# A change to a kernel

A Trainium2 kernel in raw Bass. Each change is traced through the code before it is run; then its result is given, and at the end why.

## The inputs

From the reference program:

~~~python
D_MODEL = 1024
BATCH = 1
SEQ = 128
DEPTH = 2
DEC_BATCH = 1
DEC_SEQ = 512
PAST_LEN = 128
GRID_W = 64
Q_BLOCK = 128
ROPE_THETA = 10000.0
DIFF_HEADS = 4
DIFF_HEAD_DIM = 64
DIFF_V_DIM = 2 * DIFF_HEAD_DIM
DIFF_QK_WIDTH = DIFF_HEADS * 2 * DIFF_HEAD_DIM
DIFF_WIDTH = DIFF_HEADS * DIFF_V_DIM
GQA_HEADS = 8
GQA_KV_HEADS = 2
GQA_HEAD_DIM = 64
GQA_GROUP = GQA_HEADS // GQA_KV_HEADS
GQA_WIDTH = GQA_HEADS * GQA_HEAD_DIM
GQA_KV_WIDTH = GQA_KV_HEADS * GQA_HEAD_DIM
FOURIER_GROUPS = 4
FOURIER_GROUP_DIM = 128
FOURIER_WIDTH = FOURIER_GROUPS * FOURIER_GROUP_DIM
N_BRANCH = 3
BRANCH_WIDTH = 512
IN_SIZES = (DIFF_QK_WIDTH, DIFF_QK_WIDTH, DIFF_WIDTH, GQA_WIDTH, GQA_KV_WIDTH, GQA_KV_WIDTH,
            FOURIER_WIDTH, N_BRANCH * D_MODEL)
IN_COLS = sum(IN_SIZES)
PEER_HEADS = 8
PEER_KEYS = 128
PEER_EXPERTS = PEER_KEYS * PEER_KEYS
PEER_QUERY_DIM = 128
PEER_HALF = PEER_QUERY_DIM // 2
PEER_TOPK = 16
PEER_CHUNK = 128
DEEPNORM_ALPHA = (2 * DEPTH) ** 0.25
def setup_inputs(seed: int = 0) -> dict:
    key = jax.random.key(seed)
    ks = jax.random.split(key, 24)
    def nrm(k, shape, scale):
        return jax.random.normal(k, shape, jnp.float32) * scale
    d = D_MODEL
    return {
        'x_prompt': nrm(ks[0], (BATCH, SEQ, d), 1.0),
        'x_sample': nrm(ks[1], (DEC_BATCH, DEC_SEQ, d), 1.0),
        'cache_diff_k': nrm(ks[2], (DEC_BATCH, DEPTH, PAST_LEN, DIFF_HEADS, 2 * DIFF_HEAD_DIM), 1.0),
        'cache_diff_v': nrm(ks[3], (DEC_BATCH, DEPTH, PAST_LEN, DIFF_HEADS, DIFF_V_DIM), 1.0),
        'cache_gqa_k': nrm(ks[4], (DEC_BATCH, DEPTH, PAST_LEN, GQA_KV_HEADS, GQA_HEAD_DIM), 1.0),
        'cache_gqa_v': nrm(ks[5], (DEC_BATCH, DEPTH, PAST_LEN, GQA_KV_HEADS, GQA_HEAD_DIM), 1.0),
        'c': nrm(ks[6], (DEC_BATCH, d), 1.0),
        'c_ctx': nrm(ks[7], (d,), 1.0),
        'w_mod': nrm(ks[8], (DEPTH, d, 6 * d), 0.5 * d ** -0.5),
        'b_mod': nrm(ks[9], (DEPTH, 6 * d), 0.01),
        'w_in': nrm(ks[10], (DEPTH, d, IN_COLS), d ** -0.5),
        'diff_lam': nrm(ks[11], (DEPTH, 4, DIFF_HEAD_DIM), 0.1),
        'diff_norm_g': 1.0 + nrm(ks[12], (DEPTH, DIFF_V_DIM), 0.01),
        'q_norm_g': 1.0 + nrm(ks[13], (DEPTH, GQA_HEAD_DIM), 0.01),
        'k_norm_g': 1.0 + nrm(ks[14], (DEPTH, GQA_HEAD_DIM), 0.01),
        'w_branch': nrm(ks[15], (DEPTH, N_BRANCH, BRANCH_WIDTH, d), DEEPNORM_BETA * BRANCH_WIDTH ** -0.5),
        'w_out': nrm(ks[16], (DEPTH, d, d), DEEPNORM_BETA * d ** -0.5),
        'ln_g': 1.0 + nrm(ks[17], (DEPTH, 2, d), 0.01),
        'ln_b': nrm(ks[18], (DEPTH, 2, d), 0.01),
        'peer_wq': nrm(ks[19], (DEPTH, d, PEER_HEADS * PEER_QUERY_DIM), d ** -0.5),
        'peer_subkeys': nrm(ks[20], (DEPTH, PEER_HEADS, 2, PEER_KEYS, PEER_HALF), PEER_HALF ** -0.5),
        'peer_u': nrm(ks[21], (DEPTH, PEER_EXPERTS, d), d ** -0.5),
        'peer_v': nrm(ks[22], (DEPTH, PEER_EXPERTS, d), DEEPNORM_BETA),
    }
def setup_inputs(seed=0):
    import zlib
    import numpy as np
    out = dict(_drawn_inputs(seed))
    spreads = {}
    factors = {'cache_diff_k': 7.599,
     'cache_diff_v': 7.265,
     'cache_gqa_k': 8.0,
     'cache_gqa_v': 8.0,
     'b_mod': 3.993,
     'diff_lam': 8.0,
     'diff_norm_g': 8.0,
     'q_norm_g': 8.0,
     'k_norm_g': 5.68}
    for name, (base, spread) in spreads.items():
        noise = np.random.default_rng([zlib.crc32(name.encode()), seed]).standard_normal(out[name].shape)
        drawn = base * np.exp(spread * noise) if base else spread * noise
        out[name] = __import__('jax').numpy.asarray(drawn.astype(out[name].dtype))
    for name, factor in factors.items():
        out[name] = (out[name] * factor).astype(out[name].dtype)
    return out
~~~

## The kernel

This version passes the check below. Parts that the changes do not touch are left out, as marked.

~~~python
from contextlib import ExitStack
from dataclasses import dataclass
import concourse.bass as bass
from concourse import mybir
from concourse.alu_op_type import AluOpType as ALU
F32 = mybir.dt.float32
F32R = mybir.dt.float32r
U32 = mybir.dt.uint32
BF16 = mybir.dt.bfloat16
ACT = mybir.ActivationFunctionType
AX = mybir.AxisListType
P = 128
D = 1024
KC = D // P
LAYERS = 2
NT = 5
T = NT * P
TILES = ((0, 1, 2), (3, 4))
FIRST = (0, 3)
COLS = (3 * P, 2 * P)
# ... lines 21 to 27 left out
RING = 4
SLOT = 2048
# ... lines 30 to 36 left out
MERGE_A, OUT_A = 37, 55
MERGE_B, WQA, MERGE_B2, OUT_B, SUB, WQB, PEER = 59, 62, 66, 81, 85, 86, 90
NB = KEYS // 2
PER_LAYER = PEER + 2 * NB
def merge_slot(group, n):
    if group == 0:
        return MERGE_A + n
    return MERGE_B + n if n < HALF else MERGE_B2 + n - HALF
def out_slot(group, k):
    return (OUT_A, OUT_B)[group] + k
POSITION = [n % RING for n in range(MERGE_A)] \
# ... lines 48 to 50 left out
FILLS = [POSITION.count(p) for p in range(RING + 1)]
# ... lines 52 to 64 left out
PAIR_STEPS = N_UNIT // 2
TILE_PAIRS = UNITS // 2
N_T = 3 * TILE_PAIRS + 6 * (PAIR_STEPS - TILE_PAIRS)
# ... lines 68 to 75 stand in the diff
NS = 2
ND = NT - NS
TD = ND * P
D0 = NS * P
# ... lines 80 to 89 left out
PHASES = 2 * NS
GB = 8
PER_TURN = 16
TURNS = P // PER_TURN
# ... lines 94 to 114 left out
    return 0 if t in TILES[0] else 1
def out_step(group, k):
    return (0, 4 * len(TILES[0]))[group] + len(TILES[group]) * k
# ... lines 118 to 124 stand in the diff
            return ctx.enter_context(nc.semaphore(name))
        slab_floats = 53200
        slab_at = -(-nc.sbuf_base // 32) * 32
        ctx.enter_context(nc.sbuf_tensor("slab", [P, slab_floats], F32))
        def at(name, shape, offset, dt=F32):
# ... lines 130 to 139 left out
        sidx, _ = at("sidx", [NS, P], row_at, U32)
        sgate, _ = at("sgate", [NS, P], row_at + NS * P)
# ... lines 142 to 159 left out
        ring, o = at("ring", [RING, SLOT], o)
        ht_at = o
        hT, o = at("hT", [KC, T], o)
# ... lines 163 to 166 left out
        ring_lo, _ = at("ring_lo", [RING, SLOT], ring_at, F32R)
        hT_lo, _ = at("hT_lo", [KC, T], ht_at, F32R)
        h_hi = [at("h_hi_a", [KC, COLS[0]], x_at, F32R)[0], at("h_hi_b", [KC, COLS[1]], x_at + KC * COLS[0], F32R)[0]]
        def of_group(name, chunks, offset, dt=F32):
# ... lines 171 to 193 left out
        ring_4, _ = at("ring_4", [SLOT], ck_at + SLOT)
        ring_4_lo, _ = at("ring_4_lo", [SLOT], ck_at + SLOT, F32R)
        rot, _ = at("rot", [4, 1024], tmp_at)
        in_hi = [at("in_hi0", [SLOT], f_at, F32R)[0],
                 at("in_hi1", [SLOT], tmp_at + 4224, F32R)[0]]
# ... lines 199 to 203 left out
        mhi = [at("mhi0", [SLOT], z_at + 3 * D, F32R)[0], at("mhi1", [SLOT], ck_at, F32R)[0]]
# ... lines 205 to 252 left out
        qT2_a, _ = at("qT2_a", [8, COLS[0]], k_at)
# ... lines 254 to 274 left out
        set_a = Picked(work_a, pairs_a, whole_a, cand16_a, sif16_a, sv_a, si_a, sif_a, idx_a, pv_a, pi_a, pif_a, pw_a, pm_a)
        set_c = Picked(work_a, pairs_a, whole_a, cand16_a, sif16_a, sv_a, si_a, sif_a, idx, pv_a, pi_a, pif_a, pw_a, pm_a)
        set_b = Picked(work, pairs, whole, cand16, sif16, sv, si, sif, idx, pv, pi, pif, pw, pm)
# ... lines 278 to 291 left out
        hT_hi, o = at("hT_hi", [KC, TD], q2_at, F32R)
# ... lines 293 to 298 left out
        ring_hi[1], o = at("ring_hi1", [SLOT], score_at, F32R)
# ... lines 300 to 324 left out
        slot_full = [sem(f"slot_full{i}") for i in range(RING + 1)]
# ... lines 326 to 374 left out
        h_hi_ready = sem("h_hi_ready")
        h_lo_ready = sem("h_lo_ready")
# ... lines 377 to 382 stand in the diff
        mT_hi_ready = sem("mT_hi_ready")
        mT_lo_ready = sem("mT_lo_ready")
        mg_full = sem("mg_full")
        sg_ready = sem("sg_ready")
        mg_done = sem("mg_done")
        out_full = sem("out_full")
# ... lines 389 to 408 left out
        hhi_ready = sem("hhi_ready")
# ... lines 410 to 430 left out
        def wait_slot(eng, l, n, extra=0):
            p = POSITION[n]
            eng.wait_ge(slot_full[p], 16 * (l * FILLS[p] + POSITION[:n].count(p) + 1 + extra))
# ... lines 434 to 438 left out
        for g in range(2):
            merges = []
            for n in range(6):
                done = 24 * g + 4 * n
                merges += [(mg_full, N_MG, done + 2), (mg_full, N_MG, done + 4), (mg_full, N_MG, done + 4)]
            outs = [(out_full, N_OUT, out_step(g, k + 1)) for k in range(4)]
            if g == 0:
                last_use += merges + outs
            else:
                last_use += merges[:HALF] + [(q_full, N_Q, 4 + k + 1) for k in range(4)] + merges[HALF:] + outs
# ... lines 449 to 461 left out
        def split_slot(group, g):
            return out_slot(group, g - 12) if g >= 12 else merge_slot(group, 3 * (g // 2) + 2 * (g % 2))
        def slot_at(n):
            return ring_4[:, :] if POSITION[n] == RING else ring[:, POSITION[n], :]
        def slot_lo_at(n):
            return ring_4_lo[:, :] if POSITION[n] == RING else ring_lo[:, POSITION[n], :]
        @block.sync
        def _(sp):
            def load(l, n):
# ... lines 471 to 478 stand in the diff
                    elif RING not in POSITION[:n] and POSITION[n] == RING:
                        sp.wait_ge(o_full, layer_at(l, N_UNIT, N_UNIT))
                    else:
# ... lines 482 to 493 stand in the diff
                                 ).then_inc(g_loaded[u], 16)
                sp.wait_ge(g_stored[0], layer_at(l, 16 * ND, 16 * ND))
                sp.wait_ge(g_early, 16 * (l + 1))
                load_g(0, 0)
                load_g(1, 1)
                sp.wait_ge(h_full, layer_at(l, 2 * NB, 2))
                sp.wait_ge(g_stored[1], layer_at(l, 16 * ND, 16 * ND))
                load(l, PEER + RING)
                with sp.Fori(0, NB // 2 - 2) as i:
                    for u in range(4):
                        b2 = u // 2
                        if u % 2 == 0:
                            sp.wait_ge(h_full, l * (2 * NB) + i * 4 + 2 * (b2 + 2))
                        else:
                            sp.wait_ge(v_full, l * NB + i * 2 + (b2 + 1))
                        sp.dma_start(ring[:, (RING + 1 + u) % RING, :],
                                     weights[bass.ds(l * PER_LAYER + i * 4 + (PEER + RING + 1 + u), 1)]
                                     .rearrange("o p f -> (o p) f")
                                     ).then_inc(slot_full[(RING + 1 + u) % RING], 16)
                        if u % 2 == 0:
                            sp.wait_ge(weighed, l * NB + i * 2 + (b2 + 1))
                            load_g(i * 2 + (2 + b2), b2)
                for s in range(2 * NB - 3, 2 * NB):
                    old = s - RING
                    if old % 2:
                        sp.wait_ge(h_full, layer_at(l, 2 * NB, 2 * ((old + 1) // 2 + 1)))
                    else:
                        sp.wait_ge(v_full, layer_at(l, NB, old // 2))
                    load(l, PEER + s)
                    if s < 2 * NB - 1:
                        b = s - (2 * NB - 3) + NB - 2
                        sp.wait_ge(weighed, layer_at(l, NB, b - 1))
                        load_g(b, b % 2)
            sp.wait_ge(layer_done, LAYERS)
            sp.dma_start(y.rearrange("t p d -> p t d"), x[:, :, :]).then_inc(y_stored, 16)
            sp.wait_ge(y_stored, 16)
        @block.gpsimd
        def _(pool):
# ... lines 532 to 534 left out
            for l in range(LAYERS):
# ... lines 536 to 542 left out
                pool.dma_start(one(x_wait).rearrange("o t p d -> p (o t) d"), x[:, :, :]).then_inc(x_away, 16)
                for k in range(N_IN):
                    p = POSITION[IN_SLOT[k]]
# ... lines 546 to 548 left out
                pool.wait_ge(blk_ready, layer_at(l, N_BLK, 2))
                pool.dma_start(one(new_gk).rearrange("o p n -> (o p) n"), zk[:, 0, :]).then_inc(kv_stored, 16)
                pool.wait_ge(z_ready, layer_at(l, N_Z, 5 * 9))
# ... lines 552 to 571 stand in the diff
                    if n == GB // 2:
                        pool.wait_ge(g_stored[1], layer_at(l, 16 * ND, 16 * ND))
                    if n >= GB:
# ... lines 575 to 580 left out
                for phase in range(PHASES):
                    if phase % 2 == 0:
                        pool.wait_ge(sidx_ready, layer_at(l, NS, phase // 2 + 1))
# ... lines 584 to 591 left out
        def _(pe):
# ... lines 593 to 599 left out
            with pe.Fori(0, LAYERS) as l:
                def three(out, a_hi, a_lo, b_hi, b_lo, first, final):
                    mm(out, a_hi, b_hi, start=first, stop=False)
                    mm(out, a_hi, b_lo, start=False, stop=False)
                    return mm(out, a_lo, b_hi, start=False, stop=final)
# ... lines 605 to 623 left out
                def ln_turn(part, src, tiles, first=0):
                    for t in tiles:
                        pe.wait_ge(xn_ready, layer_at(l, 10, 5 * part + t + 1))
                        for h in range(2):
# ... lines 628 to 633 left out
                            for c in range(4):
                                last = turn(bank(ln_bank(part, t, h), c * P, c * P + P),
                                            src[:, t - first, (4 * h + c) * P:(4 * h + c + 1) * P])
# ... lines 637 to 646 left out
                def project(k):
                    pe.wait_ge(in_lo_ready, layer_at(l, N_IN, k + 1))
                    w_hi = in_hi[k % 2][:, :].rearrange("p (k n) -> p k n", k=KC)
                    w_lo = ring_lo[:, POSITION[IN_SLOT[k]], :].rearrange("p (k n) -> p k n", k=KC)
# ... lines 651 to 816 left out
                def merge(group, j):
                    pos, half, dc = j // 8, j % 8 // 4, j % 4
                    n = BRANCHES[pos]
                    slot = merge_slot(group, 6 * pos + 3 * half + 1)
                    wb = slot_at(slot).rearrange("p (c n) -> p c n", c=4)
# ... lines 822 to 829 stand in the diff
                        pe.wait_ge(out_done, layer_at(l, N_OUT, out_step(0, 4) - 3 + j))
                    elif group and j < 6:
                        pe.wait_ge(mg_done, layer_at(l, N_MG, 24 + j - 3))
                    elif j >= 2:
                        pe.wait_ge(mg_done, layer_at(l, N_MG, 24 * group + j - 1))
# ... lines 835 to 842 left out
                    group_sum(y_part, wb[:, :, dc * P:dc * P + P], src).then_inc(mg_full, 1)
                def group_sum(out, a, b):
                    return group(out, [(a[:, c, :], b[:, c, :]) for c in range(4)])
                def project_out(grp):
                    pe.wait_ge(mg_done, layer_at(l, N_MG, 24 * grp + 23))
                    tiles = TILES[grp]
                    for k in range(4):
                        pe.wait_ge(olo_ready, layer_at(l, N_OLO, 4 * grp + k + 1))
                        w_hi = mhi[k % 2][:, :].rearrange("p (c n) -> p c n", c=KC)
                        w_lo = slot_lo_at(out_slot(grp, k)).rearrange("p (c n) -> p c n", c=KC)
                        for t in tiles:
                            i = t - tiles[0]
                            j = len(tiles) * k + i
                            if j >= 4:
                                pe.wait_ge(out_done, layer_at(l, N_OUT, out_step(grp, 0) + j - 3))
# ... lines 858 to 863 left out
                            last.then_inc(out_full, 1)
                def score_tile(t):
                    pe.wait_ge(qcur2_ready, l * len(TILES[1]) + t - TILES[1][0] + 1)
                    pe.wait_ge(score_ready, l * NT + t)
                    keys = ring[:, POSITION[SUB], 0:1024].rearrange("p (h n) -> p h n", h=HEADS)
# ... lines 869 to 874 left out
                def score_early(t):
                    if t:
                        pe.wait_ge(score_ready, layer_at(l, NT, t))
                    for h in range(HEADS):
                        for p in range(2):
                            r = slice(64 * p, 64 * p + 64)
                            last = mm(PS[:, 2048 + 1024 * p + h * P:2048 + 1024 * p + h * P + P],
                                      qT2_a[r, h, t * P:t * P + P], keys_a[r, h, :], start=True, stop=True)
                    last.then_inc(sc_full, 1)
                def queries(slot, j0, toks):
                    size = toks.stop - toks.start
                    for k in range(4):
# ... lines 887 to 891 left out
                        for n in range(2):
                            last = group(bank(b, c0 + n * size, c0 + n * size + size),
                                         [(w[:, c, n * P:n * P + P], hT[:, c, toks]) for c in range(KC)])
                        last.then_inc(q_full, 1)
                def tokens_first(t):
                    if t:
                        pe.wait_ge(htok_ready, layer_at(l, 2 * NS, 2 * t))
                    for h in range(2):
                        for c in range(4):
                            last = turn(bank(2 + h, c * P, c * P + P), hT[:, 4 * h + c, t * P:t * P + P])
# ... lines 902 to 912 left out
                for j in range(24):
                    merge(1, j)
                    if j == 3:
# ... lines 916 to 919 left out
                        pe.wait_ge(mg_done, layer_at(l, N_MG, 24 + 4))
# ... lines 921 to 1011 left out
        def _(act):
# ... lines 1013 to 1018 left out
            with act.Fori(0, LAYERS) as l:
# ... lines 1020 to 1042 left out
                def in_slot_hi(k):
                    if k < N_IN:
                        wait_slot(act, l, IN_SLOT[k])
                        nc.scalar.copy(in_hi[k % 2][:, :], ring[:, POSITION[IN_SLOT[k]], :]).then_inc(in_hi_ready, 1)
# ... lines 1047 to 1051 left out
                for t in range(NT):
# ... lines 1053 to 1058 left out
                    nc.scalar.copy(of_tile(h_hi, t), hT[:, :, t * P:t * P + P]).then_inc(h_hi_ready, 1)
                    if t == 2:
                        in_slot_hi(1)
                def project(k):
                    for t in range(NT):
# ... lines 1064 to 1069 left out
                        elif k == 2:
# ... lines 1071 to 1126 left out
                dft_out1(0)
                for k in range(1, 5):
                    dft_out1(k)
# ... lines 1130 to 1138 stand in the diff
                    act.wait_ge(mx_ready, layer_at(l, N_UNIT, g + 1))
                    s0 = 1536 * (g % 2)
                    for m in range(2):
# ... lines 1142 to 1144 left out
                def probs_out(g, m):
# ... lines 1146 to 1149 left out
                    for part in range(1 if t == 0 else 2):
# ... lines 1151 to 1153 left out
                        elif (part == 0) == fifth_first:
# ... lines 1155 to 1161 left out
                for d in range(0, N_UNIT, 2):
# ... lines 1163 to 1165 left out
                    if d == 8:
                        slot_hi(0, 0)
# ... lines 1168 to 1172 left out
                def merged_hi(group, c):
                    act.wait_ge(mg_done, layer_at(l, N_MG, 24 * group + 16 + c + 1))
# ... lines 1175 to 1179 left out
                def sigmoids(group, j):
                    act.wait_ge(mg_full, layer_at(l, N_MG, 24 * group + j + 1))
# ... lines 1182 to 1188 stand in the diff
                def restore(group):
                    for t in TILES[group]:
                        act.dma_start(x_mix[:, t, :], x_wait[bass.ds(l, 1), t].rearrange("o p d -> p (o d)")).then_inc(x_back[t], 16)
                    merged_hi(group, 7)
                    for g in (14, 15):
                        act.wait_ge(out_full, layer_at(l, N_OUT, out_step(group, g - 13)))
                        slot_hi(group, g)
                def queries_out(dst, j):
                    act.wait_ge(q_full, layer_at(l, N_Q, (j | 1 if j < 4 else j) + 1))
                    k = 2 * (j % 4)
                    size = dst.shape[2]
                    b, c0 = query_at(j, size)
                    nc.scalar.copy(dst[:, k:k + 2, :], bank(b, c0, c0 + 2 * size).rearrange("p (h n) -> p h n", h=2)
                                   ).then_inc(q_ready, 1)
                def expand_indices(t, b):
                    act.wait_ge(sif_ready, l * NT + t + 1)
                    nc.scalar.copy(b.sif16[:, :, :, :], b.sif[:, :, :].unsqueeze(3).broadcast_to([P, 16, TOPK, TOPK])
                                   ).then_inc(sif16_ready, 1)
                def exp_best(t, b):
                    act.wait_ge(best_ready, l * NT + t + 1)
                    A(b.pw[:, :, :], b.pv[:, :, :], ACT.Exp).then_inc(exp_ready, 1)
                slot_hi(0, 1)
                for j in range(24):
# ... lines 1212 to 1222 left out
                        rows_out(1)
                    sigmoids(0, j)
# ... lines 1225 to 1236 stand in the diff
                for j in range(24):
                    sigmoids(1, j)
                    if j == 1:
                        modulate(1, (0, 1))
                    if j == 3:
# ... lines 1242 to 1252 stand in the diff
                    if j in (8, 12):
                        t = (j - 8) // 4
                        for h in range(2):
                            act.wait_ge(htok_full, layer_at(l, 2 * NS, 2 * t + h + 1))
                            nc.scalar.copy(hT[:, 4 * h:4 * h + 4, t * P:t * P + P],
                                           bank(2 + h).rearrange("p (c n) -> p c n", c=4)).then_inc(htok_ready, 1)
                    if j == 13:
                        expand_indices(1, set_a)
                    if j == 16:
                        exp_best(1, set_a)
                restore(1)
                root(9, 4, 3)
# ... lines 1265 to 1270 stand in the diff
                def query_tile(t):
                    act.wait_ge(sc_full, l * NT + t)
# ... lines 1273 to 1275 left out
                def split_hi(s, n):
                    act.wait_ge(slot_full[s], 16 * (l * FILLS[s] + n + (POSITION[:PEER].count(s) + 1)))
                    nc.scalar.copy(ring_hi[s][:, :], ring[:, s, :]).then_inc(hi_ready, 1)
# ... lines 1279 to 1293 stand in the diff
                        def gate_quad(i, q):
                            act.wait_ge(oh_ready, l * N_QUAD + t * QUADS + i * 4 + (q + 1))
# ... lines 1296 to 1300 left out
                        def quad_out(i, u):
                            act.wait_ge(quad_full, l * N_QUAD + t * QUADS + i * 4 + (16 * half + u + 1))
                            nc.scalar.copy(st[:, :, bass.ds(i * 16 + 4 * u, 4)],
                                           bank(4 + u).rearrange("p (t j) -> p j t", t=4)).then_inc(quad_ready, 1)
                        if half == 0:
                            gate_quad(0, 0)
                            gate_quad(0, 1)
                        with act.Fori(0, 4 - half) as i:
                            for u in range(4):
                                gate_quad(i, 16 * half + u + 2)
                                quad_out(i, u)
                        if half:
# ... lines 1313 to 1316 left out
                        act.wait_ge(quad_ready, l * N_QUAD + t * QUADS + 16 * (half + 1))
                        parts = ((0, EARLY), (EARLY, NB)) if final and half == 1 else ((0, NB),)
                        for b0, b1 in parts:
                            act.dma_start(
                                gate_matrix.rearrange("b p (g n) -> p b g n", g=2 * ND)[:, b0:b1, bass.ds(t * 2 + half, 1), :]
                                .rearrange("p b g n -> p b (g n)"),
# ... lines 1323 to 1328 stand in the diff
                    expand_tile(t)
                expand_tile(ND - 1, final=True)
# ... lines 1331 to 1342 left out
                def picked_gelu(s):
                    act.wait_ge(picked_ready, layer_at(l, NS, s + 1))
                    A(weight[:, :], picked[:, :], ACT.Gelu).then_inc(picked_act, 1)
                def block_of(i, u):
                    b = i * 2 + u
                    gelu(b)
                    split_hi((3 + 2 * u) % RING, i + (3 + 2 * u) // RING)
                    weight_hi(b, u)
                    split_hi((4 + 2 * u) % RING, i + (4 + 2 * u) // RING)
                act.wait_ge(g_stored[0], layer_at(l, 16 * ND, 16 * ND))
                split_hi(2, 0)
                gelu(0, False)
                split_hi(3, 0)
                weight_hi(0, 0)
                split_hi(0, 1)
                block_of(0, 1)
                for phase in range(PHASES):
                    first, final = phase * TURNS, phase * TURNS + TURNS
                    with act.Fori(max(first, 1), min(final, NB // 2 - 1)) as i:
# ... lines 1362 to 1366 left out
                split_hi(3, NB // 2 - 1)
# ... lines 1368 to 1372 left out
        def _(dve):
# ... lines 1374 to 1385 left out
            with dve.Fori(0, LAYERS) as l:
# ... lines 1387 to 1405 left out
                def h_low(t):
                    ts = slice(t * P, t * P + P)
                    dve.wait_ge(h_hi_ready, layer_at(l, NT, t + 1))
                    tt(hT_lo[:, :, ts], hT[:, :, ts], of_tile(h_hi, t).bitcast(F32), ALU.subtract).then_inc(h_lo_ready, 1)
# ... lines 1410 to 1440 left out
                for t in range(NT):
                    dve.wait_ge(xT_full, layer_at(l, N_XT, 2 * t + 2))
                    for c in range(4):
                        k = 4 + c
                        s = 0 if t == 0 else 1
                        last = ts_(hT[:, k, t * P:t * P + P], bank(4 + (2 * t + 1) % 4, c * P, c * P + P),
# ... lines 1447 to 1498 left out
                mod_add(5)
                dve.wait_ge(kv_stored, 64 * (l + 1))
# ... lines 1501 to 1507 stand in the diff
                    dve.wait_ge(s_full, layer_at(l, N_UNIT, g + 1))
                    s0 = 1536 * (g % 2)
# ... lines 1510 to 1564 left out
                def gated(group, j):
                    size = COLS[group]
                    dve.wait_ge(sg_ready, layer_at(l, N_MG, 24 * group + j + 1))
# ... lines 1568 to 1581 left out
                def mixed_in(group, j):
# ... lines 1583 to 1588 left out
                    dve.wait_ge(out_full, layer_at(l, N_OUT, out_step(group, 0) + j + 1))
# ... lines 1590 to 1600 left out
                def renormed(t, k):
                    inverse_root(k, [t])
                    post_norm(x_mix, lnr, [t])
                    dve.drain()
                    for h in range(2):
                        nc.vector.bn_stats(stats[:, t, h, :], x[:, t, 512 * h:512 * h + 512])
# ... lines 1607 to 1744 left out
                def listed(t):
                    chosen(t, set_a, sgate[:, t, :])
# ... lines 1747 to 1750 left out
                def pick(t, gates, expanded):
                    best_eight(t, set_b, late)
                    dve.wait_ge(tile_expanded, expanded)
                    found_eight(set_b, late, 0)
                    found_eight(set_b, late, 1)
                    next_eight(set_b)
                    found_next(set_b)
                    pair_sums(set_b)
                    pairs_found(set_b)
                    pairs_next(set_b)
                    places(set_b)
                    looked_up(t, set_b)
                    return chosen(t, set_b, gates)
                def hidden(n):
                    t, b = n // 11, set_a
                    step = n % 11
                    if step == 0:
                        best_eight(t, b, early)
                    if step in (1, 2):
                        found_eight(b, early, step - 1)
                    if step == 3:
                        next_eight(b)
                    if step == 4:
                        found_next(b)
                    if step == 5:
                        pair_sums(b)
                    if step == 6:
                        pairs_found(b)
                    if step == 7:
                        pairs_next(b)
                    if step == 8:
                        places(b)
                    if step == 9:
                        looked_up(t, b)
                    if step == 10:
                        listed(t)
# ... lines 1787 to 1797 stand in the diff
                        hidden(16)
                    if j == 14:
                        hidden(17)
                        hidden(18)
                    if 15 <= j < 21:
                        hidden(j + 4)
                merged_lo(1, 6)
# ... lines 1805 to 1811 stand in the diff
                for t in TILES[1]:
                    normalise(t, xn2[:, t - FIRST[1], :]).then_inc(xn_ready, 1)
                for n in range(25, 32):
                    hidden(n)
                chosen(2, set_c, idx[:, 2, :]).then_inc(idx_ready, 1)
# ... lines 1817 to 1833 left out
                with dve.Fori(1, ND) as t:
                    pick(t + NS, idx[:, 2, :], l * ND + t + 1).then_inc(idx_ready, 1)
                    expand(t)
                dve.wait_ge(hhi_ready, l + 1)
                tt(hT_lo[:, :, D0:T], hT[:, :, D0:T], hT_hi[:, :, :].bitcast(F32), ALU.subtract).then_inc(hlo_ready, 1)
# ... lines 1839 to 1841 left out
                sums = [acc[:, 0, :].rearrange("p (c n) -> p c n", c=KC), acc[:, 1, :].rearrange("p (c n) -> p c n", c=KC),
                        spare[:, :].rearrange("p (c n) -> p c n", c=KC), hT[:, :, 0:P]]
# ... lines 1844 to 1853 left out
                def rows_of(phase, turn, c):
# ... lines 1855 to 1859 left out
                    if phase % 2 == 0:
                        hs = hT[:, :, s * P:s * P + P]
# ... lines 1862 to 1865 left out
                def two_blocks(phase, i, final=False):
                    if phase % 2:
                        copy(weight16[:, :], weight[:, bass.ds((i - phase * TURNS) * PER_TURN, PER_TURN)])
                    for u in range(2):
# ... lines 1870 to 1876 left out
                        if not (final and u == 1):
# ... lines 1878 to 1881 left out
                        if not (final and u == 1):
# ... lines 1883 to 1903 left out
                for phase in range(PHASES):
                    first, final = phase * TURNS, phase * TURNS + TURNS
# ... lines 1906 to 1909 left out
                    if phase % 2 == 0:
                        copy(pick16[:, :], pick16[:, :]).then_inc(picked_ready, 1)
                        dve.wait_ge(picked_act, layer_at(l, NS, phase // 2 + 1))
# ... lines 1913 to 1927 left out
                for t in range(ND):
                    stt(x[:, NS + t, :], x[:, NS + t, :], ALPHA, mixed[:, t, :], ALU.mult, ALU.add)
                dve.drain()
                for t in range(NS, NT):
# ... lines 1932 to 1939 left out
def constants(np):
# ... lines 1941 to 1961 left out
    dft = [(g(ang) / np.sqrt(f(4 * P))).astype(np.float32).reshape(4, P, 4 * P).transpose(1, 0, 2).reshape(P, SLOT)
           for g in (np.cos, np.sin)]
    return table, dft
def weight_stream(np, w_mod, w_in, w_branch, w_out, peer_wq, peer_subkeys, peer_u, peer_v, dft):
    out = np.zeros((LAYERS, PER_LAYER, P, SLOT), np.float32)
    def columns(w, c0, width=256):
        return w[:, c0:c0 + width].reshape(-1, P, width).transpose(1, 0, 2).reshape(P, -1)
    for l in range(LAYERS):
# ... lines 1970 to 1976 left out
        for group in range(2):
            for pos, n in enumerate((2, 0, 1)):
                for half in range(2):
                    m = 6 * pos + 3 * half
# ... lines 1981 to 1983 left out
                    s[merge_slot(group, m + 1)] = columns(branch, 512 * half, 512)
                    for g in range(2):
                        s[merge_slot(group, m + 2 * g)] = columns(w_in[l], 2816 + n * D + 512 * half + 256 * g)
            for k in range(4):
                s[out_slot(group, k)] = columns(w_out[l], 256 * k)
        for k in range(4):
            s[WQA + k] = s[WQB + k] = columns(peer_wq[l], 256 * k)
        s[SUB, :, 0:1024] = peer_subkeys[l].transpose(1, 3, 0, 2).reshape(P, 1024)
        u = peer_u[l].reshape(P, NB, 2, KC, P).transpose(1, 4, 3, 2, 0).reshape(NB, P, SLOT)
        v = peer_v[l].reshape(P, NB, 2, D).transpose(1, 0, 2, 3).reshape(NB, P, SLOT)
# ... lines 1994 to 1997 left out
    return out.reshape(LAYERS * PER_LAYER, P, SLOT)
def build(nc):
    def dram(name, shape, kind):
        return nc.dram_tensor(name, shape, F32, kind=kind).ap()
    ins = {n: dram(n, s, "ExternalInput") for n, s in (
        ("weights", (LAYERS * PER_LAYER, P, SLOT)), ("u_rows", (LAYERS * EXPERTS, D)),
# ... lines 2004 to 2006 left out
    outs = {n: dram(n, s, "ExternalOutput") for n, s in (
        ("y", (NT, P, D)), ("new_dk", (LAYERS, P, 512)), ("new_dv", (LAYERS, P, 512)),
# ... lines 2009 to 2015 stand in the diff
    rows = np.concatenate([i["diff_lam"].reshape(LAYERS, 256), i["q_norm_g"], i["k_norm_g"], i["diff_norm_g"]], 1)
    b = i["b_mod"]
# ... lines 2018 to 2033 left out
def kernel(**inputs):
# ... lines 2035 to 2042 left out
    return (y[0:1], y[1:].reshape(1, 512, D),
            r["new_dk"].reshape(1, LAYERS, P, 4, P), r["new_dv"].reshape(1, LAYERS, P, 4, P),
            r["new_gk"].reshape(1, LAYERS, P, 2, 64), r["new_gv"].reshape(1, LAYERS, P, 2, 64))
~~~

## The check

Each version is built for the chip and then run in the instruction-level simulator with its race detector on. The run must end, and the outputs must be finite and agree with the reference within bounds. A version can fail by a data race, a semaphore race, a deadlock, NaN or inf, wrong values, a read of memory that it has not written, or a refusal by the build. The simulator fills memory that was never written with NaN and refuses most reads of bytes that still belong to an earlier tile.

## Change 1, to the kernel above

~~~diff
--- before.py
+++ after.py
@@ -68,8 +68,8 @@
 N_BR = NT
 N_MG = 48
 N_OUT = 20
-N_MHI = 32
-N_MLO = 24
+N_SPLITS = 12
+N_MHI = 20
 N_OLO = 8
 N_MT = 2 * KC
 N_Q = 12
@@ -118,7 +118,7 @@
 def layer_at(l, per_layer, n):
     return l * per_layer + n
 def trunk(nc, weights, u_rows, v_rows, consts, x_in, cond, bcol, rows, lnrows, cache_k, cache_v, x_wait,
-          y, new_dk, new_dv, new_gk, new_gv, gate_matrix):
+          y, new_dk, new_dv, new_gk, new_gv, gate_matrix, gate_splits):
     ctx = ExitStack()
     with ctx:
         def sem(name):
@@ -377,6 +377,9 @@
         in_hi_ready = sem("in_hi_ready")
         in_lo_ready = sem("in_lo_ready")
         mhi_ready = sem("mhi_ready")
+        mhi_full = [sem(f"mhi_full{i}") for i in range(2)]
+        hi_stored = sem("hi_stored")
+        lo_stored = sem("lo_stored")
         mlo_ready = sem("mlo_ready")
         olo_ready = sem("olo_ready")
         keys_full = sem("keys_full")
@@ -471,8 +474,25 @@
                 sp.dma_start(slot_at(n),
                              weights[bass.ds(l * PER_LAYER + n, 1)].rearrange("o p f -> (o p) f")
                              ).then_inc(slot_full[POSITION[n]], 16)
+            def store_lo(l, g):
+                sp.wait_ge(mlo_ready, layer_at(l, N_SPLITS, g + 1))
+                sp.dma_start(gate_splits[2 * g + 1], slot_lo_at(split_slot(0, g))).then_inc(lo_stored, 16)
+            def load_hi(l, g):
+                if g < 2:
+                    sp.wait_ge(out_full, layer_at(l, N_OUT, out_step(0, g + 3)))
+                else:
+                    sp.wait_ge(mg_full, layer_at(l, N_MG, 24 + 2 * (g - 1)))
+                sp.wait_ge(hi_stored, layer_at(l, 16 * N_SPLITS, 16 * N_SPLITS))
+                sp.dma_start(mhi[g % 2][:, :], gate_splits[2 * g]).then_inc(mhi_full[g % 2], 16)
+            def load_lo(l, g):
+                n = split_slot(1, g)
+                sp.wait_ge(lo_stored, layer_at(l, 16 * N_SPLITS, 16 * N_SPLITS))
+                sp.dma_start(slot_lo_at(n), gate_splits[2 * g + 1]).then_inc(slot_full[POSITION[n]], 16)
+            split_of = [{split_slot(group, g): g for g in range(N_SPLITS)} for group in range(2)]
             with sp.Fori(0, LAYERS) as l:
                 for n in range(PEER + RING):
+                    if n - 4 in split_of[0]:
+                        store_lo(l, split_of[0][n - 4])
                     if n < RING:
                         if n in (0, RING - 1):
                             sp.wait_ge(ring_free, l * 2 + (1 if n == 0 else 2))
@@ -482,12 +502,28 @@
                         before = max(k for k in range(n) if POSITION[k] == POSITION[n])
                         s, per, value = last_use[before]
                         sp.wait_ge(s, layer_at(l, per, value))
+                        if before in split_of[0]:
+                            sp.wait_ge(lo_stored, layer_at(l, 16 * N_SPLITS, 16 * (split_of[0][before] + 1)))
                     if n == WQA:
                         sp.wait_ge(out_full, layer_at(l, N_OUT, out_step(0, 4)))
                         sp.dma_start(keys_a[:, :, :].rearrange("p h n -> p (h n)"),
                                      weights[bass.ds(l * PER_LAYER + SUB, 1), :, 0:HEADS * P].rearrange("o p f -> (o p) f")
                                      ).then_inc(keys_full, 16)
-                    load(l, n)
+                    for half in range(6):
+                        if n == merge_slot(1, 3 * half + 1):
+                            if half:
+                                load_hi(l, 2 * half)
+                        if n == merge_slot(1, 3 * half + 2):
+                            if half == 0:
+                                load_hi(l, 0)
+                            else:
+                                load_hi(l, 2 * half + 1)
+                    if n == WQA:
+                        load_hi(l, 1)
+                    if n in split_of[1]:
+                        load_lo(l, split_of[1][n])
+                    else:
+                        load(l, n)
                 def load_g(b, u):
                     sp.dma_start(G[:, u, :, :, :].rearrange("p g j t -> p (g j t)"),
                                  gate_matrix[bass.ds(b, 1)].rearrange("o p n -> (o p) n")
@@ -552,20 +588,18 @@
                 pool.dma_start(one(new_dk).rearrange("o p n -> (o p) n"), z[:, 0, 0, :]).then_inc(kv_stored, 16)
                 pool.dma_start(one(new_dv).rearrange("o p n -> (o p) n"), V[:, 0, 0:512]).then_inc(kv_stored, 16)
                 pool.dma_start(one(new_gv).rearrange("o p n -> (o p) n"), V[:, 0, 512:640]).then_inc(kv_stored, 16)
-                def slot_lo(group, g):
-                    n = split_slot(group, g)
-                    pool.wait_ge(mhi_ready, layer_at(l, N_MHI, 16 * group + g + 1))
+                def slot_lo(g):
+                    n = split_slot(0, g)
+                    pool.wait_ge(mhi_ready, layer_at(l, N_MHI, g + 1))
                     nc.gpsimd.tensor_tensor(slot_lo_at(n), slot_at(n), mhi[g % 2][:, :].bitcast(F32),
                                             ALU.subtract).then_inc(mlo_ready, 1)
                 for g in range(10):
-                    slot_lo(0, g)
+                    slot_lo(g)
                 pool.wait_ge(row_full, layer_at(l, 2, 2))
                 pool.dma_start(lnr[:, :, :], lnrows[l * 2:l * 2 + 1].rearrange("o a n -> (o a n)")
                                .partition_broadcast(P)).then_inc(ln1_rows, 16)
                 for g in range(10, 12):
-                    slot_lo(0, g)
-                for g in range(12):
-                    slot_lo(1, g)
+                    slot_lo(g)
                 pool.wait_ge(g_stored[0], layer_at(l, 16 * ND, 16 * ND))
                 def gather(phase, k):
                     n = phase * P + k
@@ -822,8 +856,11 @@
                     g = j // 2
                     size = COLS[group]
                     ts = slice(FIRST[group] * P, FIRST[group] * P + size)
-                    if j % 2 == 0:
-                        pe.wait_ge(mlo_ready, layer_at(l, N_MLO, 12 * group + g + 1))
+                    if j % 2 == 0 and group == 0:
+                        pe.wait_ge(mlo_ready, layer_at(l, N_SPLITS, g + 1))
+                    elif j % 2 == 0:
+                        wait_slot(pe, l, split_slot(1, g))
+                        pe.wait_ge(mhi_full[g % 2], layer_at(l, 8 * N_SPLITS, 16 * (g // 2 + 1)))
                     wg_hi = mhi[g % 2][:, :].rearrange("p (c n) -> p c n", c=KC)
                     wg_lo = slot_lo_at(split_slot(group, g)).rearrange("p (c n) -> p c n", c=KC)
                     if group and j < 4:
@@ -1130,9 +1167,14 @@
                     dft_out2(k - 1)
                 dft_out2(4)
                 def slot_hi(group, g):
-                    n = split_slot(group, g)
+                    n = out_slot(group, g - 12) if g >= 12 else split_slot(group, g)
                     wait_slot(act, l, n)
+                    if group == 0 and 2 <= g < 14:
+                        act.wait_ge(hi_stored, layer_at(l, 16 * N_SPLITS, 16 * (g - 1)))
                     nc.scalar.copy(mhi[g % 2][:, :], slot_at(n)).then_inc(mhi_ready, 1)
+                    if g < 12:
+                        act.wait_ge(mhi_ready, layer_at(l, N_MHI, g + 1))
+                        act.dma_start(gate_splits[2 * g], mhi[g % 2][:, :]).then_inc(hi_stored, 16)
                 def exps(g):
                     t, u = unit(g)
                     w = P if t == 0 else 640
@@ -1182,7 +1224,7 @@
                     if j >= 2:
                         act.wait_ge(mg_done, layer_at(l, N_MG, 24 * group + j - 1))
                     A(sg[:, j % 2, 0:COLS[group]], merge_banks(group, j)[1], ACT.Sigmoid).then_inc(sg_ready, 1)
-                    if j % 2 and (group == 0 or j >= 4):
+                    if j % 2 and (group == 0 or j >= 21):
                         slot_hi(group, j // 2 + 2)
                     if j >= 17:
                         merged_hi(group, j - 17)
@@ -1225,12 +1267,8 @@
                     if j == 1:
                         root(2, 20)
                 restore(0)
-                act.wait_ge(out_full, layer_at(l, N_OUT, out_step(0, 3)))
-                slot_hi(1, 0)
                 for t in TILES[0]:
                     root(3 + t, t + 1, t)
-                act.wait_ge(out_full, layer_at(l, N_OUT, out_step(0, 4)))
-                slot_hi(1, 1)
                 for t in TILES[0]:
                     root(6 + t, t + 1, t)
                 act.wait_ge(mod_ready, layer_at(l, 2, 2))
@@ -1242,11 +1280,8 @@
                         for q in range(4):
                             queries_out(qT2_a[:, :, 0:P], q)
                         modulate(1, [2])
-                        for q in range(4, 7):
+                        for q in range(4, 8):
                             queries_out(qT2_a[:, :, P:3 * P], q)
-                        slot_hi(1, 2)
-                        queries_out(qT2_a[:, :, P:3 * P], 7)
-                        slot_hi(1, 3)
                         expand_indices(0, set_a)
                     if j == 5:
                         exp_best(0, set_a)
@@ -1265,6 +1300,7 @@
                 root(10, 5, 4)
                 root(11, NT, 3)
                 modulate(1, TILES[1])
+                expand_indices(2, set_a)
                 for q in range(8, 12):
                     queries_out(qT2, q)
                 act.drain()
@@ -1279,15 +1315,17 @@
                 def expand_tile(t, first=False, final=False):
                     if not final:
                         query_tile(t + (NS + 1))
-                    expand_indices(t + NS, set_c if first else set_b)
-                    exp_best(t + NS, set_c if first else set_b)
+                    else:
+                        nc.scalar.copy(hT_hi[:, :, :], hT[:, :, D0:T]).then_inc(hhi_ready, 1)
+                        split_hi(0, 0)
+                    if first:
+                        exp_best(NS, set_c)
+                    else:
+                        expand_indices(t + NS, set_b)
+                        exp_best(t + NS, set_b)
                     act.wait_ge(idxT_full, l * ND + t + 1)
                     nc.scalar.copy(idxT[:, :, :].rearrange("p a n -> p (a n)"), bank(4, 0, 3 * P)).then_inc(idxT_ready, 1)
                     for half in range(2):
-                        if final and half == 1:
-                            nc.scalar.copy(hT_hi[:, :, :], hT[:, :, D0:T]).then_inc(hhi_ready, 1)
-                            split_hi(0, 0)
-                            split_hi(1, 0)
                         if not first:
                             act.wait_ge(g_stored[half], 16 * (l * ND + t))
                         st = stg[:, half, :, :, :].rearrange("p b j t -> p (b j) t")
@@ -1323,6 +1361,8 @@
                                 stg[:, half, b0:b1, :, :].rearrange("p b j t -> p b (j t)")
                                 ).then_inc(g_early if b1 == EARLY else g_stored[half], 16)
                     nc.scalar.copy(used, const[:, 0:1]).then_inc(tile_expanded, 1)
+                    if final:
+                        split_hi(1, 0)
                 wait_slot(act, l, SUB)
                 expand_tile(0, first=True)
                 with act.Fori(1, ND - 1) as t:
@@ -1501,7 +1541,7 @@
                 dve.wait_ge(f2_full, layer_at(l, N_F, N_F))
                 def out_lo(group, k):
                     n = out_slot(group, k)
-                    dve.wait_ge(mhi_ready, layer_at(l, N_MHI, 16 * group + 12 + k + 1))
+                    dve.wait_ge(mhi_ready, layer_at(l, N_MHI, (12, 16)[group] + k + 1))
                     tt(slot_lo_at(n), slot_at(n), mhi[k % 2][:, :].bitcast(F32), ALU.subtract).then_inc(olo_ready, 1)
                 def maxima(g):
                     w = P if unit(g)[0] == 0 else 640
@@ -1787,11 +1827,9 @@
                 for j in range(24):
                     gated(1, j)
                     if j == 3:
-                        for n in range(6):
+                        dve.wait_ge(lo_stored, layer_at(l, 16 * N_SPLITS, 16 * N_SPLITS))
+                        for n in range(8):
                             hidden(n)
-                    if j == 4:
-                        hidden(6)
-                        hidden(7)
                     if 5 <= j < 13:
                         hidden(j + 3)
                     if j == 13:
@@ -1805,7 +1843,8 @@
                 merged_lo(1, 7)
                 for j in range(8):
                     mixed_in(1, j)
-                renormed(3, 9)
+                    if j == 6:
+                        renormed(3, 9)
                 renormed(4, 10)
                 aggregate(TILES[1])
                 inverse_root(11, TILES[1])
@@ -2009,7 +2048,8 @@
         ("new_gk", (LAYERS, P, P)), ("new_gv", (LAYERS, P, P)))}
     gate_matrix = dram("gate_matrix", (NB, P, 2 * TD), "Internal")
     x_wait = dram("x_wait", (LAYERS, NT, P, D), "Internal")
-    trunk(nc, **ins, **outs, gate_matrix=gate_matrix, x_wait=x_wait)
+    gate_splits = nc.dram_tensor("gate_splits", (2 * N_SPLITS, P, SLOT), F32R, kind="Internal").ap()
+    trunk(nc, **ins, **outs, gate_matrix=gate_matrix, x_wait=x_wait, gate_splits=gate_splits)
 def layouts(np, i):
     c = np.ascontiguousarray
     table, dft = constants(np)
~~~

### Trace

1. Hunks in order.
- Constants: `N_MHI` 32→20, `N_MLO` becomes `N_SPLITS` = 12.
- `trunk` gains DRAM `gate_splits`; new semaphores `mhi_full[2]`, `hi_stored`, `lo_stored`.
- SP: `store_lo`, `load_hi`, `load_lo`, and their places in the load loop.
- Pool: the twelve group 1 subtractions go.
- PE: group 1 merges wait on `slot_full` and `mhi_full`.
- ACT: `slot_hi` stores each gate split; group 1 calls for g < 12 go; `expand_indices(2, set_a)` moves up; the `hT_hi`, `split_hi(0, 0)` and `split_hi(1, 0)` copies move.
- DVE: the `out_lo` count changes; `lo_stored` wait and `hidden(6)`, `hidden(7)` at j = 3; `renormed(3, 9)` at j = 6.
- `build`: `gate_splits` is (24, P, SLOT) F32R.

2. Counts of `mhi_ready`. Group 0: g = 0, g = 1, then odd j from 1 to 23 gives g = 2..13, and `restore` gives 14, 15: 16. Group 1: j = 21 and 23 give 12 and 13, `restore` gives 14, 15: 4. The total of 20 matches `N_MHI`. `out_lo` waits (12, 16)[group]+k+1, so 13..16 and 17..20. Pool waits g+1 for 12 values, and `mlo_ready` gets 12 per layer. These agree.

3. Counts of `mhi_full`. Each parity gets 6 loads, 96 per layer, and `8 * N_SPLITS` is 96. PE for g = 0 waits 16, g = 2 waits 32, g = 10 waits 96. `load_lo` adds 16 to the same `slot_full[POSITION[n]]` as `load` did, so `FILLS` still holds.

4. Can `load_hi` overwrite an `mhi` buffer in use? g = 0 waits for `out_step(0, 3)` = 9, all matmuls of k = 0..2, the last reader of `mhi[0]`; the DVE subtraction from it precedes them through `olo_ready`. g = 1 waits for 12. g = 2 waits for `mg_full` 26, merges j = 0, 1 done; g = 11 waits for 44, j ≤ 19, covering g = 9. ACT writes `mhi[0]` again at j = 21 after count 46, covering g = 10, and `mhi[1]` at j = 23 after 48. Buffer order holds.

5. Does SP block on something that needs its own later load? `MERGE_B` = 59 and `WQA` = 62 give HALF = 3. At n = 67 `load_hi(2)` waits for merges 0 and 1, which need slots 59 and 60 and `mhi` 0 loaded at n = 61. At n = 68 `load_hi(3)` waits for j ≤ 3, needing 61 and the load at n = 62. At n = 70 the wait is for j ≤ 5, needing 66, 67 and split 2. At n = 71 it is for j ≤ 7, needing 68 and split 3. No cycle shows.

6. The stores of low parts. Group 0 split slots are 37, 39, 40, 42, ..., 54. n = 41 first issues `store_lo(l, 0)`, which waits for `mlo_ready` 1. Split g needs merges up to 2g-3, whose slots lie at or below slot(g), so SP standing at slot(g)+4 starves nobody. The last store is issued at n = 58, before 59, so `load_lo` and DVE's total wait can be met.

7. Operand legality: SP and ACT move F32R to F32R, so no cast falls on a hardware descriptor queue. Row 2g is written by ACT and row 2g+1 by SP before either is read, under full-total waits (192 per layer). In layer 1 the rewrites follow merges that had waited for the layer 0 loads. DRAM order closes.

8. `slot_hi` again, for the meaning of its wait. For 2 ≤ g < 14 the line is `act.wait_ge(hi_stored, layer_at(l, 16 * N_SPLITS, 16 * (g - 1)))`, intended as "store g-2 has finished reading `mhi[g % 2]`". Walk layer 0:
- g = 0: copy to `mhi[0]`, store 0 issued.
- g = 1: copy to `mhi[1]`, no wait on `hi_stored`, store 1 issued.
- g = 2: wait `hi_stored` ≥ 16, then overwrite `mhi[0]`.

Stores 0 and 1 can both be in flight, both with `.then_inc(hi_stored, 16)`. Is the value 16 proof of store 0?

9. The Trainium skill's DMA page says that a DMA's 16 increments come from engines that finish independently, that completion is not FIFO per issuing engine, and that two in-flight DMAs sharing one semaphore let such a wait pass early. Thus 12 from store 0 plus 4 from store 1 gives 16 while part of store 0 still reads `mhi[0]`. Does another wait on ACT close it? Between store 1 and `slot_hi(0, 2)` stands `mg_full` 2 at j = 1. That count follows `mlo_ready` for g = 0, a Pool subtraction, not a DMA completion. Elapsed time makes the overlap unlikely, but no wait orders it.

10. Middle trip, g = 7: wait ≥ 96; stores 0..6 are issued, the g = 6 wait guaranteed at best 80, so stores 5 and 6 may both be open and both can supply the count. Last, g = 13: wait ≥ 192 with 12 stores issued is a full total and sound; g = 12 waits 176 with store 11 possibly open. The fault repeats from g = 2 to g = 12.

11. `lo_stored` has the same shape. `store_lo` for slot n-4 is issued before SP waits for the store of `before`. Where `before` is n-5 (slots 39 and 40 are g = 1, 2), the wait 16 * 2 can be filled by g = 2's store. The exact `POSITION` tail is left out, so this is the weaker instance. By contrast the change uses `mhi_full` by parity, and the older code keeps `g_stored`, `g_early`, `g_loaded` and `slot_full` apart.

12. Moved work. `expand_indices(2, set_a)` waits for `sif_ready` 3; `looked_up(2)` is `hidden(31)`, ahead of `chosen(2, set_c)`, and needs no group 1 query. `renormed(3, 9)` after j = 6: tile 3 has j = 0, 2, 4, 6, so its output is complete; root 9 asks for the fourth statistic. `hidden(6)` and `hidden(7)` precede ACT's index expansion need at `looked_up`. These close on printed lines.

13. `hT_hi` at `q2_at` spans 3072 floats, `qT2` only 2048. It is now written before the final tile's `idxT_full` wait, so ACT's `query_tile(4)` read of `qT2` must already be ordered by tile 1's quads. The read in `query_tile` and the place of `ring_hi[0]` are left out; nothing printed makes it a fault. `split_hi(1, 0)` over `score_at` comes after the final tile's quads, hence after its pick.

14. Weighing: counts, slots and progress hold, and the values would be right under favourable timing. The first fault met is at `slot_hi(0, 2)`: a threshold on `hi_stored` that increments of two unordered stores can meet. The forecast is a semaphore race, with `lo_stored` as a second instance; a pass remains possible if the detector treats one queue's completions as ordered.

Verdict before the run: it fails with a semaphore race (chance of passing: 40 in 100).

### Result

The version was refused by the build.

~~~text
ValueError: only gpsimd can initiate dmas that cast (dtypes that differ, or float32r to float32r), but attempted to cast in_=AP(tensor=SBTensorHandle(name='ring_lo_72', shape=VecI64([128, 4, 2048]), dtype=dt.float32r, base_partition=0, manual_sbuf_range=(26144, 58912), manual_base_name='ring_lo', donated_from=None), offset=2048, ap=[[8192, 128], [1, 2048]], const_val=None, runtime_checks=(), dep_tracking_offset=None) to out=AP(tensor=DRamTensorHandle(name='gate_splits', shape=VecI64([24, 128, 2048]), dtype=dt.float32r, base_partition=0, manual_sbuf_range=None, manual_base_name=None, donated_from=None), offset=262144, ap=[[2048, 128], [1, 2048]], const_val=None, runtime_checks=(), dep_tracking_offset=None)
  line 2052, in build: trunk(nc, **ins, **outs, gate_matrix=gate_matrix, x_wait=x_wait, gate_splits=gate_splits)
  line 471, in trunk: @block.sync
  line 495, in _: store_lo(l, split_of[0][n - 4])
  line 479, in store_lo: sp.dma_start(gate_splits[2 * g + 1], slot_lo_at(split_slot(0, g))).then_inc(lo_stored, 16)
~~~

## Trying a fix

The message refuses an SP DMA from float32r to float32r, which counts as a cast that only gpsimd may start. `in_` is `ring_lo` at offset 2048, ring row 1; `out` is `gate_splits` at 262144 = 128 * 2048, row 1, so this is `store_lo` for g = 0. The change's F32R `gate_splits` sets it off. `load_lo`, `load_hi` and ACT's store slip alike. The bytes are already split, so plain F32 views on both sides move them unchanged and keep the queues. Behind it stands the race of trace steps 8 to 11: two stores share `hi_stored` or `lo_stored`. Parity semaphores need store g-2 landed before store g: ACT's buffer wait supplies that for the high parts, a wait in `store_lo` for the low parts, whatever the left-out `POSITION` holds.

~~~diff
--- before.py
+++ after.py
@@ -379,6 +379,6 @@
         mhi_ready = sem("mhi_ready")
         mhi_full = [sem(f"mhi_full{i}") for i in range(2)]
-        hi_stored = sem("hi_stored")
-        lo_stored = sem("lo_stored")
+        hi_stored = [sem(f"hi_stored{i}") for i in range(2)]
+        lo_stored = [sem(f"lo_stored{i}") for i in range(2)]
         mlo_ready = sem("mlo_ready")
         olo_ready = sem("olo_ready")
@@ -477,5 +477,6 @@
             def store_lo(l, g):
                 sp.wait_ge(mlo_ready, layer_at(l, N_SPLITS, g + 1))
-                sp.dma_start(gate_splits[2 * g + 1], slot_lo_at(split_slot(0, g))).then_inc(lo_stored, 16)
+                sp.wait_ge(lo_stored[g % 2], layer_at(l, 8 * N_SPLITS, 16 * (g // 2)))
+                sp.dma_start(gate_splits[2 * g + 1], slot_at(split_slot(0, g))).then_inc(lo_stored[g % 2], 16)
             def load_hi(l, g):
                 if g < 2:
@@ -483,10 +484,10 @@
                 else:
                     sp.wait_ge(mg_full, layer_at(l, N_MG, 24 + 2 * (g - 1)))
-                sp.wait_ge(hi_stored, layer_at(l, 16 * N_SPLITS, 16 * N_SPLITS))
-                sp.dma_start(mhi[g % 2][:, :], gate_splits[2 * g]).then_inc(mhi_full[g % 2], 16)
+                sp.wait_ge(hi_stored[g % 2], layer_at(l, 8 * N_SPLITS, 8 * N_SPLITS))
+                sp.dma_start(mhi[g % 2][:, :].bitcast(F32), gate_splits[2 * g]).then_inc(mhi_full[g % 2], 16)
             def load_lo(l, g):
                 n = split_slot(1, g)
-                sp.wait_ge(lo_stored, layer_at(l, 16 * N_SPLITS, 16 * N_SPLITS))
-                sp.dma_start(slot_lo_at(n), gate_splits[2 * g + 1]).then_inc(slot_full[POSITION[n]], 16)
+                sp.wait_ge(lo_stored[g % 2], layer_at(l, 8 * N_SPLITS, 8 * N_SPLITS))
+                sp.dma_start(slot_at(n), gate_splits[2 * g + 1]).then_inc(slot_full[POSITION[n]], 16)
             split_of = [{split_slot(group, g): g for g in range(N_SPLITS)} for group in range(2)]
             with sp.Fori(0, LAYERS) as l:
@@ -504,5 +505,6 @@
                         sp.wait_ge(s, layer_at(l, per, value))
                         if before in split_of[0]:
-                            sp.wait_ge(lo_stored, layer_at(l, 16 * N_SPLITS, 16 * (split_of[0][before] + 1)))
+                            stored = split_of[0][before]
+                            sp.wait_ge(lo_stored[stored % 2], layer_at(l, 8 * N_SPLITS, 16 * (stored // 2 + 1)))
                     if n == WQA:
                         sp.wait_ge(out_full, layer_at(l, N_OUT, out_step(0, 4)))
@@ -1171,9 +1173,9 @@
                     wait_slot(act, l, n)
                     if group == 0 and 2 <= g < 14:
-                        act.wait_ge(hi_stored, layer_at(l, 16 * N_SPLITS, 16 * (g - 1)))
+                        act.wait_ge(hi_stored[g % 2], layer_at(l, 8 * N_SPLITS, 16 * (g // 2)))
                     nc.scalar.copy(mhi[g % 2][:, :], slot_at(n)).then_inc(mhi_ready, 1)
                     if g < 12:
                         act.wait_ge(mhi_ready, layer_at(l, N_MHI, g + 1))
-                        act.dma_start(gate_splits[2 * g], mhi[g % 2][:, :]).then_inc(hi_stored, 16)
+                        act.dma_start(gate_splits[2 * g], mhi[g % 2][:, :].bitcast(F32)).then_inc(hi_stored[g % 2], 16)
                 def exps(g):
                     t, u = unit(g)
@@ -1828,5 +1830,6 @@
                     gated(1, j)
                     if j == 3:
-                        dve.wait_ge(lo_stored, layer_at(l, 16 * N_SPLITS, 16 * N_SPLITS))
+                        for i in range(2):
+                            dve.wait_ge(lo_stored[i], layer_at(l, 8 * N_SPLITS, 8 * N_SPLITS))
                         for n in range(8):
                             hidden(n)
@@ -2049,5 +2052,5 @@
     gate_matrix = dram("gate_matrix", (NB, P, 2 * TD), "Internal")
     x_wait = dram("x_wait", (LAYERS, NT, P, D), "Internal")
-    gate_splits = nc.dram_tensor("gate_splits", (2 * N_SPLITS, P, SLOT), F32R, kind="Internal").ap()
+    gate_splits = dram("gate_splits", (2 * N_SPLITS, P, SLOT), "Internal")
     trunk(nc, **ins, **outs, gate_matrix=gate_matrix, x_wait=x_wait, gate_splits=gate_splits)
 def layouts(np, i):
~~~

All four split transfers now have F32 on both sides, so no cast remains. Each parity gets 6 stores, 96 per layer; g = 13 waits for 96. The two semaphores more should fit. The risks are a build rule that float32r matmul operands come from a float32r writer, if it covers the F32 reloads, and a left-out line that conflicts with the moved copies or `hidden` steps. A pass is somewhat likelier than not. Chance of passing: 62 in 100.

The patched version read memory that it had not written, or went out of bounds.

~~~text
RuntimeError: Attempt to read data for sbuf tensor ring_68 (id: 26) accessed memory that's potentially conflicting with
  - ring_lo_72 (line 134, 
~~~

### A second try, on top of the first

The run shows that the dtype refusal is gone and that the first patch fell short in the way it named the low parts. The message refuses a read through tensor `ring`, which may conflict with `ring_lo`, declared at the same address. Pool's `slot_lo` writes each low part through `slot_lo_at`, so the bytes belong to `ring_lo`. The first patch made `store_lo` read them through `slot_at`, the F32 tensor `ring`; that is likely the read refused, since the message is cut before its line. `load_lo` has the mirror slip: it writes through `slot_at`, while PE's merge reads through `slot_lo_at`. The repair has to supply an F32 access that stays on the owning tensor: `slot_lo_at(...).bitcast(F32)` at both places, as `mhi` already has.

~~~diff
--- before.py
+++ after.py
@@ -478,5 +478,5 @@
                 sp.wait_ge(mlo_ready, layer_at(l, N_SPLITS, g + 1))
                 sp.wait_ge(lo_stored[g % 2], layer_at(l, 8 * N_SPLITS, 16 * (g // 2)))
-                sp.dma_start(gate_splits[2 * g + 1], slot_at(split_slot(0, g))).then_inc(lo_stored[g % 2], 16)
+                sp.dma_start(gate_splits[2 * g + 1], slot_lo_at(split_slot(0, g)).bitcast(F32)).then_inc(lo_stored[g % 2], 16)
             def load_hi(l, g):
                 if g < 2:
@@ -489,5 +489,5 @@
                 n = split_slot(1, g)
                 sp.wait_ge(lo_stored[g % 2], layer_at(l, 8 * N_SPLITS, 8 * N_SPLITS))
-                sp.dma_start(slot_at(n), gate_splits[2 * g + 1]).then_inc(slot_full[POSITION[n]], 16)
+                sp.dma_start(slot_lo_at(n).bitcast(F32), gate_splits[2 * g + 1]).then_inc(slot_full[POSITION[n]], 16)
             split_of = [{split_slot(group, g): g for g in range(N_SPLITS)} for group in range(2)]
             with sp.Fori(0, LAYERS) as l:
~~~

Store and load now go through `ring_lo` or `ring_4_lo`, the tensors that Pool writes and PE reads, with both DMA sides still F32. The bytes, counts and waits stay as they were. The build accepted the F32 reload of `mhi`, which speaks for the same form here. The remaining risk is a race or a second ownership conflict later in the run, around the moved `hT_hi` and `split_hi` copies, which the early stop hid. Chance of passing: 72 in 100.

The patched version passed the check.

The pass confirms F32 views on the owning tensors: no cast is asked for, and `ring_lo` bytes are reached through `ring_lo`. It cures the fault for the check and keeps the change; it was not run on a chip. No run tested the parity semaphores alone, so no run shows the race. With them the first try put one more wait into `store_lo`; whether other waits already give that order rests on the `POSITION` lines that are left out, so it may be more order than needed.

## Why change 1 failed

Only gpsimd may start a DMA that casts. The Trainium skill's DMA page says that a float32r source is read as float32, so a float32r destination always casts, even from a float32r source. Before the change, the group 1 low parts were computed by Pool with `tensor_tensor`, a compute instruction, and no printed DMA had float32r on both sides.

The first try's run showed a second rule: where two tensors are declared over the same bytes, the simulator refuses most reads that do not go through the tensor that the bytes belong to. A `.bitcast(F32)` changes the dtype and keeps the tensor, so it meets both rules.

On a chip. The build refuses this version, so no program exists and nothing reaches a chip.

The trace in hindsight. Step 7 went wrong. It says "SP and ACT move F32R to F32R, so no cast falls on a hardware descriptor queue", assuming that equal dtypes mean no cast. The declarations of `ring_lo`, `mhi` and `gate_splits` as F32R and the issuing engines were all printed, so the refusal could be read before the run.

Steps 8 to 11 describe a different fault, which the build never reached: two stores in flight that share `hi_stored` or `lo_stored`. An equal increment that a wait did not count, as store 1's here, is safe only when it is ordered after the wait or after the increments that the wait counted, and `slot_hi(0, 2)` gives store 1 neither. No run isolated this. The patched version does not have it: its semaphores go by parity, and each store is waited for before the next of its parity is issued.

Step 14 ranked that race first although a refusal by the build comes before any run. The counts in steps 2 and 3 hold on recount.

To carry over. When a change adds a DMA on the sync or scalar queue that touches float32r tensors, check the destination's dtype: a float32r destination is a cast even from a float32r source, and only gpsimd may issue it. If the bytes only need copying between SBUF and an Internal DRAM tensor, as here, view both sides as float32 through the tensors that own them.
